# A change to a kernel

A Trainium2 kernel in Tile for eight cores. Each change is traced through the code before it is run; then its result is given, and at the end why.

## The inputs

From the reference program:

~~~python
D_MODEL = 1024
BATCH = 1
SEQ = 256
DEPTH = 2
CHUNK = 64
QBLK = 128
EPS = 1e-6
A_HEADS = 8
A_HEAD_DIM = 64
A_WIDTH = A_HEADS * A_HEAD_DIM
A_DECAY_LORA = 64
A_AAA_LORA = 64
A_GATE_LORA = 128
A_GN_EPS = 64e-5
A_DECAY_SCALE = 0.6065306597126334
A_SHIFT_COLS = 3 * A_WIDTH + A_DECAY_LORA + A_AAA_LORA + A_GATE_LORA
A_SPLIT_POINTS = (A_WIDTH, 2 * A_WIDTH, 3 * A_WIDTH, 3 * A_WIDTH + A_DECAY_LORA,
                  3 * A_WIDTH + A_DECAY_LORA + A_AAA_LORA)
B_HEADS = 8
B_HEAD_DIM = 64
B_WIDTH = B_HEADS * B_HEAD_DIM
C_HEADS = 4
C_QK_DIM = 64
C_V_DIM = 2 * C_QK_DIM
C_QK_COLS = C_HEADS * 2 * C_QK_DIM
C_WIDTH = C_HEADS * C_V_DIM
ROPE_THETA = 500000.0
C_ROT_DIMS = C_QK_DIM // 4
N_BRANCHES = 3
D_FF = 2816
CONV_WIDTH = 3
GROUP_POINTS = (A_SHIFT_COLS,
                A_SHIFT_COLS + 3 * B_WIDTH,
                A_SHIFT_COLS + 3 * B_WIDTH + 2 * C_QK_COLS + C_WIDTH)
IN_COLS = GROUP_POINTS[2] + N_BRANCHES * D_MODEL
def setup_float32(seed: int = 0) -> dict:
    key = jax.random.key(0)
    ks = iter(jax.random.split(key, 40))
    nrm = lambda shape, scale: scale * jax.random.normal(next(ks), shape, jnp.float32)
    L, D = DEPTH, D_MODEL
    return {
        'x': nrm((BATCH, SEQ, D), 1.0),
        'norm_mix_g': 1.0 + nrm((L, D), 0.02),
        'norm_ffn_g': 1.0 + nrm((L, D), 0.02),
        'w_in': nrm((L, D, IN_COLS), D ** -0.5),
        'rwkv_mu': jax.random.uniform(next(ks), (L, A_SHIFT_COLS), jnp.float32),
        'rwkv_w0': nrm((L, A_WIDTH), 0.5),
        'rwkv_w_up': nrm((L, A_DECAY_LORA, A_WIDTH), 0.5 * A_DECAY_LORA ** -0.5),
        'rwkv_a0': nrm((L, A_WIDTH), 0.5),
        'rwkv_a_up': nrm((L, A_AAA_LORA, A_WIDTH), 0.5 * A_AAA_LORA ** -0.5),
        'rwkv_g_up': nrm((L, A_GATE_LORA, A_WIDTH), A_GATE_LORA ** -0.5),
        'rwkv_k_k': 0.85 + nrm((L, A_WIDTH), 0.05),
        'rwkv_k_a': 1.0 + nrm((L, A_WIDTH), 0.05),
        'rwkv_r_k': nrm((L, A_HEADS, A_HEAD_DIM), 0.1),
        'rwkv_ln_w': 1.0 + nrm((L, A_WIDTH), 0.02),
        'rwkv_ln_b': nrm((L, A_WIDTH), 0.02),
        'diff_lambda': nrm((L, 4, C_QK_DIM), 0.1),
        'diff_subln_g': 1.0 + nrm((L, C_V_DIM), 0.02),
        'w_branch_a': nrm((L, A_WIDTH, D), A_WIDTH ** -0.5),
        'w_branch_b': nrm((L, B_WIDTH, D), B_WIDTH ** -0.5),
        'w_branch_c': nrm((L, C_WIDTH, D), C_WIDTH ** -0.5),
        'w_out': nrm((L, D, D), D ** -0.5),
        'ffn_w_up': nrm((L, D, 2 * D_FF), D ** -0.5),
        'ffn_conv_w': nrm((L, CONV_WIDTH, 2 * D_FF), CONV_WIDTH ** -0.5),
        'ffn_conv_b': nrm((L, 2 * D_FF), 0.02),
        'ffn_w_down': nrm((L, D_FF, D), D_FF ** -0.5),
        'norm_final_g': 1.0 + nrm((D,), 0.02),
    }
def setup_float32(seed=0):
    import zlib
    import numpy as np
    out = dict(_drawn_inputs(seed))
    spreads = {}
    factors = {'norm_ffn_g': 2.879,
     'rwkv_k_k': 8.0,
     'rwkv_ln_w': 7.148,
     'rwkv_ln_b': 6.401,
     'diff_lambda': 5.249,
     'diff_subln_g': 4.801,
     'ffn_conv_b': 2.954,
     'norm_final_g': 2.794}
    for name, (base, spread) in spreads.items():
        noise = np.random.default_rng([zlib.crc32(name.encode()), seed]).standard_normal(out[name].shape)
        drawn = base * np.exp(spread * noise) if base else spread * noise
        out[name] = __import__('jax').numpy.asarray(drawn.astype(out[name].dtype))
    for name, factor in factors.items():
        out[name] = (out[name] * factor).astype(out[name].dtype)
    return out
def setup_inputs():
    return {k: jnp.asarray(v).astype(jnp.bfloat16) for k, v in setup_float32(0).items()}
~~~

## The kernel

This version passes the check below. Parts that the changes do not touch are left out, as marked.

~~~python
from contextlib import ExitStack
import numpy as np
import ml_dtypes
import concourse.bass as bass
from concourse import mybir
F32 = mybir.dt.float32
BF = mybir.dt.bfloat16
ACTF = mybir.ActivationFunctionType
ALU = mybir.AluOpType
AX = mybir.AxisListType
ALL = ("core_a", "core_b", "hbm")
L = 2
KAP = 0.6065306597126334 / 2.0
NEG = -1.0e30
# ... lines 15 to 23 left out
def _consts():
    i = np.arange(128)
    eye = (i[:, None] == i[None, :]).astype(np.float32)
    ge = (i[:, None] >= i[None, :]).astype(np.float32)
    lt = (i[:, None] < i[None, :]).astype(np.float32)
    le = (i[:, None] <= i[None, :]).astype(np.float32)
    mid = (i <= 63).astype(np.float32)[:, None]
    cum = np.concatenate([le - mid, lt - mid], axis=1)
    rope = np.zeros((128, 128), np.float32)
    for m in range(2):
        for d in range(8):
            rope[m * 64 + d + 8, m * 64 + d] = -1.0
            rope[m * 64 + d, m * 64 + d + 8] = 1.0
# ... lines 37 to 40 left out
    for m in range(2):
        for b in range(2):
            cs[m * 64 + b * 8:m * 64 + b * 8 + 8] = np.cos(ang)
            sn[m * 64 + b * 8:m * 64 + b * 8 + 8] = np.sin(ang)
    rs_ = np.arange(128)
    rl = np.arange(256)
    negb = NEG * np.concatenate([((127 - rs_)[None, :] >= i[:, None]), ((255 - rl)[None, :] >= 128 + i[:, None])], axis=1).astype(np.float32)
    parts = [("eye", eye), ("ones", np.ones((128, 128), np.float32)), ("cum", cum), ("mar", np.concatenate([lt, le], axis=1)),
             ("rope", rope), ("cos", cs), ("sin", sn), ("negb", negb)]
# ... lines 50 to 54 left out
    tab = np.concatenate([a for _, a in parts], axis=1).astype(ml_dtypes.bfloat16)
    per = []
    for r in range(8):
# ... lines 58 to 61 left out
        per.append(np.concatenate([msk, cs[:, h * 128:h * 128 + 128], sn[:, h * 128:h * 128 + 128]], axis=1))
    per = np.stack(per).astype(ml_dtypes.bfloat16)
    return off, tab, per
# ... lines 65 to 68 left out
        pp = es.enter_context(tc.psum_pool(name="pp", bufs=1))
        _body(tc, nc, ins, outs[0], sb, pp, es)
def _body(tc, nc, ins, out, sb, pp, es):
    V, S, G, T, SP = nc.vector, nc.scalar, nc.gpsimd, nc.tensor, nc.sync
# ... lines 73 to 78 left out
    thalf = T.partition_id() % 2
    vhalf = V.partition_id() % 2
# ... lines 81 to 84 left out
    def sbt(shape, dt, name):
        cnt[0] += 1
        nb = int(np.prod(shape[1:])) * (4 if dt == F32 else 2)
        if name in ("xt", "xg0", "xsc", "of"):
            return sb.tile(shape, dt, name=f"{name}_{cnt[0]}", tag="big", bufs=3)
        if inlayer[0]:
            return sb.tile(shape, dt, name=f"{name}_{cnt[0]}", tag=name, bufs=NB.get(name, 1))
        return sb.tile(shape, dt, name=f"{name}_{cnt[0]}")
    alt = {"pj": 0, "pa": 0, "px": 0, "pb": 0}
    def ps(tag, shape=None, dt=F32):
        cnt[0] += 1
        shape = shape or [128, 256]
        full = [128, 512] if dt == F32 else [128, 1024]
        if tag in alt:
            alt[tag] ^= 1
            tag = f"{tag}{alt[tag]}"
        t = pp.tile(full, dt, name=f"{tag}_{cnt[0]}", tag=tag, bufs=1)
        n = int(np.prod(shape[1:]))
        v = t[0:shape[0], 0:n]
        if len(shape) == 3:
            v = v.rearrange("p (a b) -> p a b", a=shape[1])
        return v
    def mm(o, l, r, start, stop, **kw):
        return T.matmul(o, lhsT=l, rhs=r, start=start, stop=stop, **kw)
    NT = tab_np.shape[1]
    eye = sbt([128, 128], BF, "eye")
# ... lines 111 to 113 left out
    per = sbt([128, 512], BF, "per")
    def C(n):
        o, w = off[n]
        return tab[:, o:o + w]
    groups = {
# ... lines 119 to 126 left out
        "ck": (704, 128, 3840, "c"),
# ... lines 128 to 135 left out
    for l in range(L):
# ... lines 137 to 144 left out
        ws.append(w)
# ... lines 146 to 153 left out
    def load_win(l, names):
        src = ins["w_in"][l]
        for n in names:
# ... lines 157 to 159 left out
            elif mul == "c":
                sl = src[:, bass.ds(chead * 128 + base, wd)]
            else:
                sl = src[:, bass.ds(pid * mul + base, wd)]
# ... lines 164 to 171 left out
    def load_up(l, gs=(0, 1)):
        for g in gs:
            dma(out=ws[l].up[:, :, 352 * g:352 * g + 352],
                in_=ins["ffn_w_up"][l][:, bass.ds(pid * 352 + 2816 * g, 352)].rearrange("(k p) c -> p k c", p=128))
# ... lines 176 to 184 left out
    wup = sbt([128, L, 64], BF, "wup")
    aup = sbt([128, L, 64], BF, "aup")
    gup = sbt([128, L, 64], BF, "gup")
    lnw = sbt([128, L, 64], BF, "lnw")
    lnb = sbt([128, L, 64], BF, "lnb")
    dlam = sbt([128, L, 4, 64], BF, "dlam")
# ... lines 191 to 193 left out
    SP.dma_start(out=eye[:], in_=tab_d[:, 0:128])
    for tb in range(2):
        SP.dma_start(out=xt[:, tb, :], in_=ins["x"][0, tb * 128:(tb + 1) * 128, :])
    S.dma_start(out=prow[0:8, :], in_=ins["norm_mix_g"][0].rearrange("(k p) -> k p", p=128))
    for l in range(L):
        S.dma_start(out=prow[8 + 2 * l:10 + 2 * l, :], in_=ins["rwkv_mu"][l, 1536:1792].rearrange("(w c) -> w c", w=2))
    V.memset(wup[:], 0.0)
    G.dma_start(out=p64[:, 0:192].rearrange("l (g c) -> l g c", g=3),
                in_=ins["rwkv_mu"][:, 0:1536].rearrange("l (g c) -> l g c", g=3)[:, :, bass.ds(gpid * 64, 64)])
# ... lines 203 to 208 left out
    e1 = off["rope"][0]
    load_win(0, ("dd", "k", "r"))
    SP.dma_start(out=tab[:, 128:e1], in_=tab_d[:, 128:e1])
    load_win(0, ("ck", "cq"))
    SP.dma_start(out=tab[:, e1:], in_=tab_d[:, e1:])
    load_win(0, ("v", "qb", "kb", "vb", "cv"))
    SP.dma_start(out=per[:], in_=per_d[bass.ds(pid, 1), :, :].rearrange("o p c -> (o p) c"))
# ... lines 216 to 219 left out
    SP.dma_start(out=prow2[0:1, :], in_=ins["norm_mix_g"][1:2, bass.ds(pid * 128, 128)])
# ... lines 221 to 224 left out
    SP.dma_start(out=crow[0:6, :].rearrange("r (g c) -> r g c", g=2),
                 in_=ins["ffn_conv_w"][:, :, :].rearrange("l j (g c) -> (l j) g c", g=2)[:, :, bass.ds(pid * 352, 352)])
    SP.dma_start(out=crow[6:8, :].rearrange("r (g c) -> r g c", g=2),
                 in_=ins["ffn_conv_b"][:, :].rearrange("l (g c) -> l g c", g=2)[:, :, bass.ds(pid * 352, 352)])
    SP.dma_start(out=xsl[:], in_=ins["x"][0, :, bass.ds(pid * 128, 128)].rearrange("(b p) d -> p b d", p=128))
# ... lines 230 to 236 left out
    for n, shp in (("PB", [128, 256]), ("PK", [128, 256]), ("kq", [128, 256]), ("tdw", [128, 256]), ("th", [128, 2, 128]),
                   ("aum", [128, L, 2, 128]), ("PAR", [128, 2, 2, 128]),
                   ("ZT", [128, 128]), ("kBp", [128, 256]), ("rkk", [128, 256]), ("qr2", [128, 2, 128])):
# ... lines 240 to 255 left out
    fst = sbt([128, 1], F32, "fst")
    V.memset(fst[:], 0.0)
    vtz = sbt([128, 2, 128], BF, "vtz")
    V.memset(vtz[:], 0.0)
    md = [sbt([128, 4, 2, 128], BF, f"md{l}") for l in range(L)]
    for l in range(L):
# ... lines 262 to 264 left out
    for n, shp, dt in (("BC", [128, 8, 256], BF), ("A", [128, 8, 128], BF), ("M", [128, 8, 256], BF), ("X1", [128, 8, 256], BF),
# ... lines 266 to 268 left out
        dests.append(exs[n][:])
    exs["F0"], exs["F1"] = exs["BC"], exs["M"]
    cc = es.enter_context(tc.collective(replica_groups=[list(range(8))], shared_outs=dests, sems=14 * L))
# ... lines 272 to 280 left out
    def tr_small(dst, src, n):
        T.transpose(dst, src, eye[0:n, 0:n])
# ... lines 283 to 288 left out
        S.activation(out=dact[0:64, 0:1], in_=src[0:64], func=func)
# ... lines 290 to 298 left out
    for tb in range(2):
        S.activation(out=junk[:], in_=xt[:, tb, :], func=ACTF.Square, accum_out=ss0[:, tb:tb + 1])
    for k in range(8):
        p = ps(("px", "pb")[k % 2], [128, 256], BF)
        for tb in range(2):
            T.transpose(p[:, tb * 128:(tb + 1) * 128], xt[:, tb, k * 128:(k + 1) * 128], eye[:])
        V.tensor_scalar(out=xg0[:, k, :], in0=p, scalar1=pcol[:, k:k + 1], scalar2=None, op0=ALU.mult)
# ... lines 306 to 315 left out
    V.tensor_scalar(out=omu[:], in0=pcol[:, 14:18], scalar1=-1.0, scalar2=1.0, op0=ALU.mult, op1=ALU.add)
    okr = sbt([128, 4], F32, "okr")
    V.tensor_scalar(out=okr[:, 0:2], in0=p64c[:, 0:2], scalar1=-1.0, scalar2=1.0, op0=ALU.mult, op1=ALU.add)
    V.tensor_scalar(out=okr[0:64, 2:4], in0=p64c[0:64, 2:4], scalar1=-1.0, scalar2=1.0, op0=ALU.mult, op1=ALU.add)
# ... lines 320 to 328 left out
    def build_md(l, E, idx):
        for i in idx:
            n = 64 if i == 2 else 128
            for j in range(2):
                sc = mucol(l, i, j)
                if E is S:
                    S.activation(out=md[l][0:n, i, j, 0:n], in_=eye[0:n, 0:n], func=ACTF.Copy, scale=sc[0:n])
                else:
                    E.tensor_scalar(out=md[l][0:n, i, j, 0:n], in0=eye[0:n, 0:n], scalar1=sc[0:n], scalar2=None, op0=ALU.mult)
# ... lines 338 to 341 left out
    der = sbt([64, 5, L], F32, "der")
    V.tensor_scalar(out=der[:, 0, :], in0=p64c[0:64, 6:8], scalar1=-1.0, scalar2=None, op0=ALU.mult)
    V.tensor_scalar(out=der[:, 1, :], in0=p64c[0:64, 6:8], scalar1=0.5, scalar2=None, op0=ALU.mult)
    V.tensor_scalar(out=der[:, 2, :], in0=p64c[0:64, 4:6], scalar1=0.5, scalar2=None, op0=ALU.mult)
    V.tensor_scalar(out=der[:, 3, :], in0=p64c[0:64, 8:10], scalar1=0.5, scalar2=None, op0=ALU.mult)
    V.tensor_scalar(out=der[:, 4, :], in0=p64c[0:64, 8:10], scalar1=-0.5, scalar2=1.0, op0=ALU.mult, op1=ALU.add)
    rkc = sbt([128, L], BF, "rkc")
# ... lines 349 to 351 left out
    def make_rs(ss):
        ve = sbt([128, 2], F32, "ve0")
        V.tensor_scalar(out=ve[:], in0=ss, scalar1=1.0 / 1024.0, scalar2=1e-6, op0=ALU.mult, op1=ALU.add)
        vr = sbt([128, 2], F32, "vr0")
        G.tensor_tensor(out=vr[:], in0=ve[:], in1=mhalf[:], op=ALU.pow)
        return vr
# ... lines 358 to 360 left out
    def bc_rs(vr, name, bank="pb"):
        dgr = sbt([128, 2, 128], F32, "dgr")
        for tb in range(2):
            V.tensor_scalar(out=dgr[:, tb, :], in0=eye[:], scalar1=vr[:, tb:tb + 1], scalar2=None, op0=ALU.mult)
        p = ps(bank)
        T.matmul(p, lhsT=onesf[:], rhs=dgr[:].rearrange("p a b -> p (a b)"), start=True, stop=True)
        rs = sbt([128, 256], F32, name)
        S.copy(rs[:], p)
        return rs
    ssn = ss0
    guh = sbt([128, L, 64], BF, "guh")
    nlam, subgs = [], []
    subg = sbt([128, L], F32, "subg")
    nl = sbt([128, L], F32, "nl")
    pr = sbt([128, 2 * L, 64], F32, "pr")
    lsm = sbt([128, 2 * L], F32, "lsm")
    lex = sbt([128, L, 2], F32, "lex")
    def lam_pool():
        G.tensor_scalar(out=guh[:], in0=gup[:], scalar1=0.5, scalar2=None, op0=ALU.mult)
        d4 = dlam[:].rearrange("p l a c -> p (l a) c")
        G.tensor_tensor(out=pr[:], in0=d4[:, 0:4 * L:2, :], in1=d4[:, 1:4 * L:2, :], op=ALU.mult)
    def lam_pe():
        ppr2 = ps("pj0", [128, 6], BF)
        tr_small(ppr2, prow2[:, :], 6)
        V.tensor_copy(pcol[:, 8:14], ppr2)
    def lam_sum():
        V.tensor_reduce(out=lsm[:], in_=pr[:], axis=AX.X, op=ALU.add)
        S.activation(out=lex[:].rearrange("p l a -> p (l a)"), in_=lsm[:], func=ACTF.Exp)
    def lam_fin():
        V.tensor_tensor(out=nl[:], in0=lex[:, :, 1], in1=lex[:, :, 0], op=ALU.subtract)
        for l in range(L):
            linit = 0.8 - 0.6 * float(np.exp(-0.3 * l))
            V.tensor_scalar(out=nl[:, l:l + 1], in0=nl[:, l:l + 1], scalar1=-linit, scalar2=None, op0=ALU.add)
            V.tensor_scalar(out=subg[:, l:l + 1], in0=pcol[:, 12 + l:13 + l], scalar1=1.0 - linit, scalar2=None, op0=ALU.mult)
            nlam.append(nl[:, l:l + 1])
            subgs.append(subg[:, l:l + 1])
    def late_setup():
        xs = sbt([128, 256], F32, "xs")
        p = ps("pb", [128, 256], BF)
        for tb in range(2):
            T.transpose(p[:, tb * 128:(tb + 1) * 128], xsl[:, tb, :], eye[:])
        S.copy(xs[:], p)
        gfh = sbt([128, L], F32, "gfh")
# ... lines 404 to 409 left out
        for g in range(2):
            S.copy(cw[:, 3 * g:3 * g + 2, :], pc[:, 3 * g:3 * g + 2, :])
            S.copy(cw[0:96, 3 * g + 2, :], pc[0:96, 3 * g + 2, :])
        return xs, gfh, cw
    def dg_list(l):
        def one(j, t):
            fw = FT[t % 3][1]
            return lambda: V.tensor_scalar(out=dg[0:fw, j, t, 0:fw], in0=eye[0:fw, 0:fw], scalar1=cw[0:fw, t, l * 3 + j:l * 3 + j + 1], scalar2=None,
# ... lines 418 to 421 left out
    xall = xg0
    xs = None
    for l in range(L):
        w = ws[l]
        PAR, PB, PK, kq, tdw, ZT, th = [padded[n] for n in ("PAR", "PB", "PK", "kq", "tdw", "ZT", "th")]
        v2 = lambda t: t.rearrange("p (c t) -> p c t", c=2)
        lt, le, ml = C("mar")[:, 0:128], C("mar")[:, 128:256], None
        bc2 = lambda t: t.unsqueeze(1).to_broadcast([128, 2, 128])
# ... lines 430 to 438 left out
                return True
            return f
        def proj(c, pt, rhs, n=None):
            n = n or (lambda k: rhs[:, k, :])
            return [pmm(pt, w.win[:, k, c:c + 128], n(k), k == 0, k == 7) for k in range(8)]
        def run(fs):
            for f in fs:
                f()
        def mixmm(o, idx, b):
            mm(o, md[l][:, idx, 0, :], b[:, 0:256], True, False)
            mm(o, md[l][:, idx, 1, :], b[:, 1:257], False, True)
        def vbproj(c, pt):
            return [pmm(pt, xall[:, k, c * 128:(c + 1) * 128], w.win[:, k, 832:1024], k == 0, k == 7) for k in range(8)]
        if True:
            b0, b1, b2, b3 = mixbuf
            kBp, qr_, rkk = padded["kBp"], padded["qr2"], padded["rkk"]
            qB = b2
            pp0 = ps("pj0")
            pp1 = ps("pj1")
            def projh(c, pt, h):
                return [pmm(pt[:, HS[h]], w.win[:, k, c:c + 128], xall[:, k, HS[h]], k == 0, k == 7) for k in range(8)]
            fdd = projh(128, pp0, 0) + projh(0, pp1, 0) + projh(128, pp0, 1) + projh(0, pp1, 1)
            run(fdd[0:1])
            if l > 0:
                hold[0] = lastmm[0]
                load_win(l, ("cq", "v", "qb", "kb", "vb", "cv", "ga", "gb", "gc"))
                load_br(l)
                load_up(l)
            run(fdd[1:32])
            vr = make_rs(ssn[:])
            dgr = sbt([128, 2, 128], F32, "dgr")
            prs = ps("pb1")
            for tb in range(2):
                V.tensor_scalar(out=dgr[:, tb, :], in0=eye[:], scalar1=vr[:, tb:tb + 1], scalar2=None, op0=ALU.mult)
                mm(prs[:, HS[tb]], onesf[:], dgr[:, tb, :], True, True)
            rs = sbt([128, 256], F32, "rs")
            if l == 0:
# ... lines 476 to 485 stand in the diff
            for j in range(2):
                mm(paa, aum[:, l, j, :], b0[:, j:j + 256], j == 0, j == 1)
            S.activation(out=tdw[0:64, :], in_=pdw[0:64, :], func=ACTF.Tanh)
            tha = sbt([64, 256], BF, "tha")
# ... lines 490 to 496 stand in the diff
            S.activation(out=th[:, :, 0:64], in_=pz, func=ACTF.Tanh, scale=0.5)
# ... lines 498 to 508 stand in the diff
            km = sbt([64, 256], BF, "km")
            V.tensor_scalar(out=km[:], in0=tha[:], scalar1=der[:, 3, l:l + 1], scalar2=der[:, 4, l:l + 1], op0=ALU.mult, op1=ALU.add)
            ab = sbt([64, 256], BF, "ab")
            V.tensor_tensor(out=ab[:], in0=pk[0:64, :], in1=a1[:], op=ALU.mult)
            E1 = sbt([64, 256], BF, "E1")
            E1i = sbt([64, 256], BF, "E1i")
            E2 = sbt([64, 256], BF, "E2")
            S.activation(out=v2(E1i[:]), in_=pcum[:, :, 0:128], func=ACTF.Exp, scale=KAP)
            S.activation(out=v2(E2[:]), in_=pcum[:, :, 128:256], func=ACTF.Exp, scale=-KAP)
            S.activation(out=v2(E1[:]), in_=pcum[:, :, 0:128], func=ACTF.Exp, scale=-KAP)
            fd0 = sbt([64, 1], F32, "fd0")
            S.copy(fd0[:], pcum[:, 0, 127:128])
            pn = ps("pa1", [128, 2])
            for c in range(2):
                mm(pn[:, c:c + 1], kq[:, c * 128:(c + 1) * 128], C("ones")[:, 0:1], True, True)
            V.tensor_tensor(out=PB[0:64, :], in0=ab[:], in1=E1i[:], op=ALU.mult)
            V.scalar_tensor_tensor(out=PAR[0:64, :, 0, :], in0=v2(pk[0:64, :]), scalar=der[:, 0, l:l + 1], in1=v2(E2[:]), op0=ALU.mult, op1=ALU.mult)
            pvk = ps("pj1", [128, 2, 256])
# ... lines 527 to 553 stand in the diff
            G.tensor_tensor(out=raq[:], in0=cqs[:], in1=per[:, 256:384], op=ALU.mult)
            for k in range(6, 8):
                G.tensor_tensor(out=xsc[:, k, :], in0=xall[:, k, :], in1=rs[:], op=ALU.mult)
            plc0 = ps("pa1", [128, 128], BF)
            plc1 = ps("pj0", [128, 128], BF)
# ... lines 559 to 567 stand in the diff
            mm(prq, C("rope"), cqs[:], True, True)
            fd = sbt([64, 1], F32, "fd")
# ... lines 570 to 577 stand in the diff
                mm(pq[:, 1, :], P[c], Pt[c], True, True)
                if i < 5:
                    mm(pq[:, 0, :], Pt[c], P[c], True, True)
                sq[c] = pq
            def evac(i, c):
                nq = sbt([128, 2, 128], BF, "nq")
                ev = V.tensor_copy if c == 0 else S.copy
                if i < 5:
                    ev(nq[:], sq[c])
                else:
                    ev(nq[:, 1, :], sq[c][:, 1, :])
                P[c], Pt[c] = nq[:, 0, :], nq[:, 1, :]
            Ts = [None]
            def tcopy():
                t_ = sbt([128, 2, 128], BF, "Ts")
                S.copy(t_[:], Tp)
                Ts[0] = t_
            def tmul():
                for c in range(2):
                    mm(Tp[:, c, :], P[c], Ts[0][:, c, :], False, True, skip_group_check=True)
            square(0, 0)
            square(0, 1)
# ... lines 600 to 617 stand in the diff
                G.tensor_tensor(out=qr_[m * 64:(m + 1) * 64, m, :], in0=raq[m * 64:(m + 1) * 64, :], in1=rbq[m * 64:(m + 1) * 64, :], op=ALU.add)
# ... lines 619 to 632 stand in the diff
            V.tensor_tensor(out=PK[0:64, :], in0=kp[:], in1=E1i[:], op=ALU.mult)
            V.tensor_tensor(out=kBp[64:128, ::-1], in0=pqk[64:128, :], in1=rs[64:128, :], op=ALU.mult)
            pv = ps("px0", [128, 2, 64])
            for c in range(2):
                for j in range(2):
                    mm(pv[:, c, :], b2[:, c * 128 + j:c * 128 + j + 128], md[l][:, 2, j, 0:64], j == 0, j == 1)
            square(3, 0)
            square(3, 1)
            tmul()
            vt = vtz[:, :, 0:64]
            S.copy(vt, pv)
            p2 = ps("px1", [128, 2, 128])
            for c in range(2):
                mm(p2[:, c, :], PK[:, c * 128:(c + 1) * 128], PAR[:, c, 0, :], True, True)
            pcs = ps("pb0", [128, 2, 256])
# ... lines 648 to 653 stand in the diff
            LMK = sbt([128, 2, 128], BF, "LMK")
            V.tensor_tensor(out=LMK[:], in0=p2, in1=bc2(lt), op=ALU.mult)
            square(4, 0)
            square(4, 1)
            tmul()
# ... lines 659 to 672 stand in the diff
            mm(pR[:, 128:192], PAR[:, 1, 0, :], eye[:, 0:64], True, True)
            Rs = sbt([128, 192], BF, "Rs")
            square(5, 0)
# ... lines 676 to 682 stand in the diff
            for c in range(2):
                mm(p2r[:, 2 + c, :], PB[:, c * 128:(c + 1) * 128], PAR[:, c, 1, :], True, True)
            if l == 0:
                lam_sum()
# ... lines 687 to 738 stand in the diff
            mm(po0, LMKr[:, 0, :], vt[:, 0, :], True, False)
            mm(po0, LMBr[:, 0, :], U0[:], False, True)
# ... lines 741 to 762 stand in the diff
            V.tensor_scalar(out=om[:, 1:386], in0=omt[:, 1:386], scalar1=-0.5, scalar2=0.5, op0=ALU.mult, op1=ALU.add)
# ... lines 764 to 790 stand in the diff
            G.tensor_tensor(out=vsr[:], in0=s3[:], in1=mhalf[:, 0:1], op=ALU.pow)
            ABt = sbt([128, 3, 128], BF, "ABt")
            V.tensor_tensor(out=ABt[:, 0, ::-1], in0=Rb[:, 0:128], in1=Rb[:, 1:129], op=ALU.subtract)
            V.tensor_tensor(out=ABt[:, 1:3, :].rearrange("p a b -> p (a b)")[:, ::-1], in0=Rb[:, 129:385], in1=Rb[:, 130:386], op=ALU.subtract)
            for c in range(2):
                V.bn_aggr(out=mv[:, c, :], in_=st6[:, c, :])
            ve = sbt([128, 2], F32, "ve")
# ... lines 798 to 819 stand in the diff
            pay_i = V.tensor_scalar(out=payb[:, 0:128], in0=pyc, scalar1=subgs[l], scalar2=None, op0=ALU.mult)
            w1 = sbt([128, 2, 64], F32, "w1")
            b1_ = sbt([128, 2, 64], F32, "b1")
            for c in range(2):
                V.scalar_tensor_tensor(out=b1_[:, c, :], in0=vt[:, c, :], scalar=gb_[:, c, 64:65], in1=lnb[:, l, :], op0=ALU.mult, op1=ALU.add)
            b2_ = sbt([128, 2, 64], F32, "b2")
            G.tensor_tensor(out=b2_[:], in0=b1_[:], in1=gb_[:, :, 0:64], op=ALU.mult)
            V.tensor_tensor(out=w1[:], in0=gb_[:, :, 0:64], in1=lnw[:, l, :].unsqueeze(1).to_broadcast([128, 2, 64]), op=ALU.mult)
            y = sbt([128, 2, 64], BF, "y")
# ... lines 829 to 838 stand in the diff
            S.copy(payb[:, 128:256], pob)
            for c in range(2):
                V.scalar_tensor_tensor(out=y[:, c, :], in0=t1[:, c, :], scalar=vrg[:, c:c + 1], in1=b2_[:, c, :], op0=ALU.mult, op1=ALU.add)
            exBC = bcast("BC", payb[:], l)
            py = ps("pa0", [128, 128], BF)
            T.transpose(py, y[:].rearrange("p c v -> p (c v)"), eye[:])
            payA = sbt([128, 128], BF, "payA")
            V.tensor_copy(payA[:], py)
            exA = bcast("A", payA[:], l)
            run(fgt[4:16])
            gts = []
            for gi in range(3):
                if gi == 2:
                    pgt = ps("pj0")
                    run(proj(1280, pgt, xsc))
                else:
                    pgt = pgg[:, gi, :]
                gt_ = sbt([128, 256], BF, "gt")
                S.activation(out=gt_[:], in_=pgt, func=ACTF.Tanh, scale=0.5)
                gts.append(gt_)
            if l == 0:
                xs, gfh, cw = late_setup()
            xsg = sbt([128, 256], F32, "xsg")
            G.tensor_scalar(out=xsg[:], in0=xs[:], scalar1=pcol[:, 9 + l:10 + l], scalar2=None, op0=ALU.mult)
            pmC = ps("px0")
            for h in range(4):
                i_ = mm(pmC.rearrange("p (a t) -> p a t", a=2), w.wc[:, h, :], exBC[:, 2 * h:2 * h + 2, 0:128], h == 0, h == 3)
                if h == 0:
                    hold[0] = i_
                    load_dn(l, (0,))
            mC = sbt([128, 256], F32, "mC")
            V.scalar_tensor_tensor(out=mC[:], in0=gts[2][:], scalar=1.0, in1=pmC, op0=ALU.add, op1=ALU.mult)
            mB = sbt([128, 256], F32, "mB")
            for i in range(2):
                pmB = ps(("pb0", "pb1")[i], [128, 128])
                for h in range(8):
                    mm(pmB, w.wb[64 * i:64 * i + 64, h, :], exBC[64 * i:64 * i + 64, h, 128:256], h == 0, h == 7)
# ... lines 876 to 889 left out
            preload(ACTF.Silu, paym[:, 0:1])
# ... lines 891 to 893 left out
            run(dgs[0:10])
# ... lines 895 to 905 left out
            def stats(xsv, n, filler=()):
                sqs = sbt([128, 256], BF, "sqs")
                pst = ps("pb0", [128, 2])
                for tb in range(2):
                    S.activation(out=sqs[:, HS[tb]], in_=xsv[:, HS[tb]], func=ACTF.Square)
                    mm(pst[:, tb:tb + 1], sqs[:, HS[tb]], C("ones")[:, 0:1], True, True)
                run(filler[0:3])
                stp = sbt([128, 2], F32, "stp")
                V.tensor_copy(stp[:], pst)
                run(filler[3:])
                st_ = bcast(n, stp[:], l)
                ss = sbt([128, 2], F32, "ss")
                V.tensor_reduce(out=ss[:], in_=st_[:].rearrange("p r t -> p t r"), axis=AX.X, op=ALU.add)
# ... lines 919 to 921 left out
            gn = pcol[:, 8:9] if l + 1 < L else pcol[:, 11:12]
            xs1g = sbt([128, 256], F32, "xsg")
            pus = {}
            def up(t, gi, bank, h=None, kr=(0, 8)):
# ... lines 926 to 930 left out
                for k in range(*kr):
# ... lines 932 to 935 left out
                    if l + 1 < L and t == 0 and gi == 0 and k == 0 and h == 0:
# ... lines 937 to 948 left out
            def silu(t):
                fw = FT[t][1]
                sl_ = sbt([128, 256], BF, "sl")
                S.activation(out=sl_[0:fw, :], in_=pcv[t, 0][0:fw, :], func=ACTF.Silu, bias=cw[0:fw, t, 6 + l:7 + l])
# ... lines 953 to 969 left out
            up(0, 0, "pj0", 0)
            up(0, 1, "pj1", 0)
            up(0, 0, "pj0", 1)
            up(0, 1, "pj1", 1)
            vr1 = make_rs(ss1[:])
            G.tensor_scalar(out=xs1g[:], in0=xs1[:], scalar1=gn, scalar2=None, op0=ALU.mult)
            rs1 = bc_rs(vr1, "rs", "px1")
            up(1, 0, "pb0")
# ... lines 978 to 981 left out
            up(1, 1, "pb1")
# ... lines 983 to 989 left out
            exF[0] = glu(0)
            uev(1, 1)
            conv(1, 1, "pa0")
            uev(2, 0)
            up(2, 1, "px1", 0)
            pus21 = [pus[2, 1]]
            conv(2, 0, "pa1")
            silu(2)
            exF[1] = glu(1)
            pus21.append(ps("pb0"))
            for k in range(8):
                mm(pus21[1][0:96, HS[1]], w.up[:, k, 608:704], x1[:, k, HS[1]], k == 0, k == 7)
            for h in range(2):
                V.tensor_tensor(out=ubuf[5][0:96, 2 + 128 * h:130 + 128 * h], in0=pus21[h][0:96, HS[h]], in1=rs1[0:96, HS[h]], op=ALU.mult)
            fw = FT[2][1]
            act2 = sbt([128, 256], BF, "act2")
            for h in range(2):
                pc2 = ps(("pa0", "pb1")[h], [128, 128])
                for j in range(3):
                    mm(pc2[0:fw, :], dg[0:fw, j, 5, 0:fw], ubuf[5][0:fw, j + 128 * h:j + 128 * h + 128], j == 0, j == 2)
                i_ = V.scalar_tensor_tensor(out=act2[0:fw, HS[h]], in0=pc2[0:fw, :], scalar=cw[0:fw, 5, 6 + l:7 + l], in1=acts[2][0:fw, HS[h]],
                                            op0=ALU.add, op1=ALU.mult)
                exF2 = bcast("F2", act2[0:fw, HS[h]], l, h)
            if l + 1 < L:
                hold[0] = i_
                load_win(l + 1, ("ck",))
                preload(ACTF.Exp, act2[0:96, 0:1])
            pds = [ps("pj0", [128, 128]), ps("pj1", [128, 128])]
            def down(t, h):
                src = exF2 if t == 2 else exF[t]
                for r in range(8):
                    mm(pds[h], w.dn[0:FT[t][1], t, r, :], src[:, r, HS[h]], t == 0 and r == 0, t == 2 and r == 7)
            payx2 = sbt([128, 256], BF, "payx")
            xs = sbt([128, 256], F32, "xs")
            down(0, 0)
            down(0, 1)
            for h in range(2):
                down(1, h)
# ... lines 1028 to 1039 stand in the diff
                xall = x2
    of = sbt([128, 2, 1024], BF, "of")
    xf = sbt([128, 2, 1024], BF, "of")
    vr = make_rs(ssn[:])
    for tb in range(2):
        for q in range(2):
            p = ps(("pa0", "pa1", "px0", "px1")[2 * tb + q], [128, 4, 128], BF)
            for k in range(4):
                T.transpose(p[:, k, :], x2[:, 4 * q + k, HS[tb]], eye[:])
            (V.tensor_copy if q else S.copy)(xf[:, tb, 512 * q:512 * q + 512], p.rearrange("p a b -> p (a b)"))
    for tb in range(2):
        for q in range(2):
            sl = slice(512 * q, 512 * q + 512)
            V.tensor_scalar(out=of[:, tb, sl], in0=xf[:, tb, sl], scalar1=vr[:, tb:tb + 1], scalar2=None, op0=ALU.mult)
            (S if q else SP).dma_start(out=out[0, tb * 128:(tb + 1) * 128, sl], in_=of[:, tb, sl])
~~~

## The check

Each version is built for the chip and then run in the instruction-level simulator with its race detector on. The run must end, and the outputs must be finite and agree with the reference within bounds. A version can fail by a data race, a semaphore race, a deadlock, NaN or inf, wrong values, a read of memory that it has not written, or a refusal by the build. The simulator fills memory that was never written with NaN and refuses most reads of bytes that still belong to an earlier tile. Tile gives a tile its slot at its first write; tiles of one tag take their slots in the order in which the code first writes them, while other ready work may be reordered; a deadlock over slots is found when the kernel is built. The race detector takes semaphore waits and drains, with what follows from them, as order. Queue order serves between TensorE's matmuls and transposes, except in the row-tile case below; on another engine it does not order a compute instruction's write after an earlier compute instruction's read, whatever the distance. It also counts as data races, when nothing orders them, two engines on one PSUM bank and 32-partition quadrant, reads included; two matmuls from different row tiles of one tiling mode into one bank and quadrant; and two Pool instructions in which different Q7 cores both read or both write the same 16 partitions, the cores being counted from each operand's start partition. A wait on an engine's compute instruction covers its earlier compute instructions. Most reads of SBUF or PSUM bytes last written under another tensor's name are refused, padding included.

## Change 1, to the kernel above

~~~diff
--- before.py
+++ after.py
@@ -476,10 +476,12 @@
                 build_md(0, G, (2, 3))
             pck = ps("pb0")
             fck = proj(704, pck, xall)
-            run(fck[0:4])
+            run(fck)
             S.copy(rs[:], prs)
             V.tensor_tensor(out=b0[:, 1:257], in0=pp0, in1=rs[:], op=ALU.mult)
             V.tensor_tensor(out=b1[:, 1:257], in0=pp1, in1=rs[:], op=ALU.mult)
+            ck = sbt([128, 256], BF, "ck")
+            V.tensor_tensor(out=ck[:], in0=pck, in1=rs[:], op=ALU.mult)
             pdw = ps("pa0")
             mixmm(pdw, 0, b0)
             paa = ps("pa1")
@@ -490,7 +492,6 @@
             S.activation(out=tha[:], in_=paa[0:64, :], func=ACTF.Tanh, scale=0.5, bias=der[:, 2, l:l + 1])
             pk = ps("px1")
             mixmm(pk, 1, b1)
-            run(fck[4:5])
             pz = ps("pa0", [128, 2, 64])
             for c in range(2):
                 mm(pz[:, c, :], tdw[:, c * 128:(c + 1) * 128], wup[:, l, :], True, True)
@@ -498,11 +499,15 @@
             pcum_ = ps("px0", [128, 2, 256])
             mm(pcum_, C("ones"), C("cum").unsqueeze(1).to_broadcast([128, 2, 256]), True, True)
             pcum = pcum_[0:64]
-            run(fck[5:8])
+            pcq = ps("pj0", [128, 128])
+            fcq = proj(576, pcq, None, lambda k: xall[:, k, bass.ds(thalf * 128, 128)])
+            run(fcq[0:4])
             for c in range(2):
                 mm(pcum_[:, c, :], th[:, c, :], C("cum"), False, True, skip_group_check=True)
-            pcq = ps("pj0", [128, 128])
-            run(proj(576, pcq, None, lambda k: xall[:, k, bass.ds(thalf * 128, 128)]))
+            prkq = ps("pb0", [128, 384])
+            prk, prq = prkq[:, 0:256], prkq[:, 256:384]
+            mm(prk, C("rope"), ck[:], True, True)
+            run(fcq[4:8])
             S.activation(out=kq[0:64, :], in_=pk[0:64, :], func=ACTF.Square, scale=k_k(l))
             a1 = sbt([64, 256], BF, "a1")
             V.tensor_scalar(out=a1[:], in0=tha[:], scalar1=der[:, 1, l:l + 1], scalar2=der[:, 1, l:l + 1], op0=ALU.mult, op1=ALU.add)
@@ -527,27 +532,27 @@
             pvq, pqk = pvk[:, 0, :], pvk[:, 1, :]
             fvq = proj(384, pvq, xall)
             fkb = proj(448, pqk, xall)
-            run(fvq[0:4])
+            run(fvq)
             p1 = ps("pa0", [128, 2, 128])
             for c in range(2):
                 mm(p1[:, c, :], PB[:, c * 128:(c + 1) * 128], PAR[:, c, 0, :], True, True)
-            ck = sbt([128, 256], BF, "ck")
-            V.tensor_tensor(out=ck[:], in0=pck, in1=rs[:], op=ALU.mult)
             n2m = sbt([128, 2], F32, "n2m")
             V.tensor_scalar(out=n2m[:], in0=pn, scalar1=1e-24, scalar2=None, op0=ALU.max)
             n2r = sbt([128, 2], F32, "n2r")
             V.reciprocal(n2r[:], n2m[:])
+            cqs = sbt([128, 128], BF, "cqs")
+            V.tensor_tensor(out=cqs[:], in0=pcq, in1=rs[:, bass.ds(vhalf * 128, 128)], op=ALU.mult)
+            rbk = sbt([128, 256], BF, "rbk")
+            V.tensor_tensor(out=rbk[:], in0=prk, in1=C("sin"), op=ALU.mult)
             xsc = sbt([128, 8, 256], BF, "xsc")
             rak = sbt([128, 256], BF, "rak")
             raq = sbt([128, 128], BF, "raq")
             rsb = sbt([64, 256], BF, "rsb")
             S.copy(rsb[:], pk[64:128, :])
-            run(fvq[4:7])
+            run(fkb[0:7])
             LMB = sbt([128, 2, 128], BF, "LMB")
             for c in range(2):
                 V.scalar_tensor_tensor(out=LMB[:, c, :], in0=p1[:, c, :], scalar=n2r[:, c:c + 1], in1=lt, op0=ALU.mult, op1=ALU.mult)
-            cqs = sbt([128, 128], BF, "cqs")
-            V.tensor_tensor(out=cqs[:], in0=pcq, in1=rs[:, bass.ds(vhalf * 128, 128)], op=ALU.mult)
             for k in range(6):
                 G.tensor_tensor(out=xsc[:, k, :], in0=xall[:, k, :], in1=rs[:], op=ALU.mult)
             G.tensor_tensor(out=rak[:], in0=ck[:], in1=C("cos"), op=ALU.mult)
@@ -559,9 +564,7 @@
             lc = sbt([128, 2, 128], BF, "lc")
             P, Pt = [lc[:, 0, :], lc[:, 1, :]], [LMB[:, 0, :], LMB[:, 1, :]]
             T.transpose(plc0, LMB[:, 0, :], eye[:])
-            prkq = ps("pb0", [128, 384])
-            prk, prq = prkq[:, 0:256], prkq[:, 256:384]
-            mm(prk, C("rope"), ck[:], True, True)
+            run(fkb[7:8])
             T.transpose(plc1, LMB[:, 1, :], eye[:])
             V.tensor_copy(lc[:, 0, :], plc0)
             S.copy(lc[:, 1, :], plc1)
@@ -570,8 +573,6 @@
             V.tensor_tensor(out=fd[:], in0=pcum[:, 1, 128:129], in1=fd0[:], op=ALU.subtract)
             kp = sbt([64, 256], BF, "kp")
             V.tensor_tensor(out=kp[:], in0=pk[0:64, :], in1=km[:], op=ALU.mult)
-            run(fvq[7:8])
-            run(fkb[0:1])
             sq = [None, None]
             def square(i, c):
                 pq = ps(("pa0", "pa1")[c], [128, 2, 128])
@@ -600,18 +601,23 @@
             Tp = ps("pj0", [128, 2, 128])
             mm(Tp, eye[:], eye[:].unsqueeze(1).to_broadcast([128, 2, 128]), True, False)
             mm(Tp, eye[:], LMB[:], False, True)
-            run(fkb[1:3])
+            pvb = ps("pb1", [128, 2, 192])
+            fvb = vbproj(0, pvb[:, 0, :]) + vbproj(1, pvb[:, 1, :])
             evac(0, 0)
             evac(0, 1)
             tcopy()
-            rbk = sbt([128, 256], BF, "rbk")
-            V.tensor_tensor(out=rbk[:], in0=prk, in1=C("sin"), op=ALU.mult)
-            rbq = sbt([128, 128], BF, "rbq")
-            V.tensor_tensor(out=rbq[:], in0=prq, in1=per[:, 384:512], op=ALU.mult)
+            V.tensor_tensor(out=b2[:, 1:257], in0=pvq, in1=rs[:], op=ALU.mult)
             square(1, 0)
             square(1, 1)
             tmul()
-            run(fkb[3:5])
+            run(fvb[0:3])
+            evac(1, 0)
+            evac(1, 1)
+            tcopy()
+            S.activation(out=fst[0:64, :], in_=fd[:], func=ACTF.Exp, scale=KAP)
+            rbq = sbt([128, 128], BF, "rbq")
+            V.tensor_tensor(out=rbq[:], in0=prq, in1=per[:, 384:512], op=ALU.mult)
+            V.tensor_tensor(out=PAR[0:64, :, 1, :], in0=v2(rsb[:]), in1=v2(E1[:]), op=ALU.mult)
             kr_ = sbt([128, 256], BF, "ro")
             G.tensor_tensor(out=kr_[:], in0=rak[:], in1=rbk[:], op=ALU.add)
             for m in range(2):
@@ -619,14 +625,10 @@
             G.tensor_tensor(out=rkk[0:64, :], in0=rsb[:], in1=kp[:], op=ALU.mult)
             if l == 0:
                 lam_pool()
-            evac(1, 0)
-            evac(1, 1)
-            tcopy()
-            V.tensor_tensor(out=b2[:, 1:257], in0=pvq, in1=rs[:], op=ALU.mult)
             square(2, 0)
             square(2, 1)
             tmul()
-            run(fkb[5:8])
+            run(fvb[3:6])
             evac(2, 0)
             evac(2, 1)
             tcopy()
@@ -648,6 +650,7 @@
             def score(m):
                 mm(pcs[:, m, :], eye[:], per[:, 0:256], True, False)
                 mm(pcs[:, m, :], qr_[:, m, :], kr_[:], False, True)
+            score(0)
             evac(3, 0)
             evac(3, 1)
             tcopy()
@@ -659,14 +662,14 @@
             pbt = ps("pj1", [128, 2, 128], BF)
             T.transpose(pbt[:, 0, :], PB[:, 0:128], eye[:])
             T.transpose(pbt[:, 1, :], PK[:, 0:128], eye[:])
-            pvb = ps("pb1", [128, 2, 192])
-            fvb = vbproj(0, pvb[:, 0, :]) + vbproj(1, pvb[:, 1, :])
-            run(fvb[0:3])
+            score(1)
             bt = sbt([128, 2, 128], BF, "bt")
             evac(4, 0)
             evac(4, 1)
             tcopy()
-            V.tensor_tensor(out=PAR[0:64, :, 1, :], in0=v2(rsb[:]), in1=v2(E1[:]), op=ALU.mult)
+            nm = sbt([128, 2], F32, "nm")
+            nmx = sbt([128, 2], F32, "nmx")
+            V.tensor_reduce(out=nm[:, 0:1], in_=pcs[:, 0, :], axis=AX.X, op=ALU.max)
             pR = ps("px0", [128, 192])
             for c in range(2):
                 mm(pR[:, c * 64:c * 64 + 64], LMK[:, c, :], vt[:, c, :], True, True)
@@ -676,7 +679,7 @@
             square(5, 1)
             tmul()
             S.copy(Rs[:], pR)
-            score(0)
+            S.copy(bt[:], pbt)
             p2r = ps("px1", [128, 4, 128])
             for c in range(2):
                 mm(p2r[:, c, :], PK[:, c * 128:(c + 1) * 128], PAR[:, c, 1, :], True, True)
@@ -687,52 +690,55 @@
             evac(5, 0)
             evac(5, 1)
             tcopy()
-            S.copy(bt[:], pbt)
-            nm = sbt([128, 2], F32, "nm")
-            nmx = sbt([128, 2], F32, "nmx")
+            V.tensor_reduce(out=nm[:, 1:2], in_=pcs[:, 1, :], axis=AX.X, op=ALU.max)
+            V.tensor_scalar(out=nmx[:], in0=nm[:], scalar1=-0.125, scalar2=None, op0=ALU.mult)
             pR2 = ps("px0", [128, 192])
             mm(pR2, eye[:], Rs[:], True, True)
             mm(pR2[:, 0:64], Pt[0], Rs[:, 0:64], False, True, skip_group_check=True)
             mm(pR2[:, 64:192], Pt[1], Rs[:, 64:192], False, True, skip_group_check=True)
-            score(1)
-            V.tensor_reduce(out=nm[:], in_=pcs, axis=AX.X, op=ALU.max)
-            V.tensor_scalar(out=nmx[:], in0=nm[:], scalar1=-0.125, scalar2=None, op0=ALU.mult)
             Rp = sbt([128, 192], BF, "Rp")
             S.copy(Rp[:], pR2)
-            pz_ = ps("pj1", [128, 384])
-            mm(pz_, eye[:], C("negb"), True, True)
-            mm(pz_[:, 0:128], qB[:, 1:129], kBp[:, 128:256], False, True, skip_group_check=True)
+            run(fvb[6:9])
             Tf = Ts[0]
             pU0 = ps("pj0", [128, 64])
             mm(pU0, Tf[:, 0, :], Rp[:, 0:64], True, True)
             pzt = ps("pa1", [128, 128])
             mm(pzt, Rp[:, 64:192], Tf[:, 1, :], True, True)
-            mm(pz_[:, 128:384], qB[:, 129:257], kBp[:], False, True, skip_group_check=True)
+            pz_ = ps("pj1", [128, 384])
+            mm(pz_, eye[:], C("negb"), True, True)
             pS = ps("pa0", [128, 64])
             mm(pS, bt[:, 1, :], vt[:, 0, :], True, False)
-            U0 = sbt([128, 64], BF, "U0")
-            V.tensor_scalar(out=U0[:], in0=pU0, scalar1=n2r[:, 0:1], scalar2=None, op0=ALU.mult)
             LMBr = sbt([128, 2, 128], BF, "LMBr")
             LMKr = sbt([128, 2, 128], BF, "LMKr")
             V.tensor_tensor(out=LMBr[:], in0=p2r[:, 2:4, :], in1=bc2(le), op=ALU.mult)
-            S.activation(out=fst[0:64, :], in_=fd[:], func=ACTF.Exp, scale=KAP)
+            U0 = sbt([128, 64], BF, "U0")
+            V.tensor_scalar(out=U0[:], in0=pU0, scalar1=n2r[:, 0:1], scalar2=None, op0=ALU.mult)
+            V.tensor_tensor(out=LMKr[:], in0=p2r[:, 0:2, :], in1=bc2(le), op=ALU.mult)
+            sums = sbt([128, 2], F32, "sums")
+            es_ = []
+            def soft(m):
+                e_ = sbt([128, 256], BF, "e")
+                S.activation(out=e_[:], in_=pcs[:, m, :], func=ACTF.Exp, scale=0.125, bias=nmx[:, m:m + 1], accum_out=sums[:, m:m + 1])
+                es_.append(e_)
+            soft(0)
             S.copy(ZT[0:64, :], pzt[64:128, :])
+            soft(1)
+            mm(pz_[:, 0:128], qB[:, 1:129], kBp[:, 128:256], False, True, skip_group_check=True)
+            mm(pz_[:, 128:384], qB[:, 129:257], kBp[:], False, True, skip_group_check=True)
             mm(pS, bt[:, 0, :], U0[:], False, True)
             pU1 = ps("pj0", [128, 64])
             mm(pU1, Tf[:, 1, :], Rp[:, 64:128], True, False)
-            run(fvb[3:8])
+            run(fvb[9:13])
             S0 = sbt([128, 64], BF, "S0")
             V.tensor_scalar(out=S0[:], in0=pS, scalar1=fst[:], scalar2=None, op0=ALU.mult)
-            sums = sbt([128, 2], F32, "sums")
-            es_ = []
-            for m in range(2):
-                e_ = sbt([128, 256], BF, "e")
-                S.activation(out=e_[:], in_=pcs[:, m, :], func=ACTF.Exp, scale=0.125, bias=nmx[:, m:m + 1], accum_out=sums[:, m:m + 1])
-                es_.append(e_)
             S.activation(out=omt[:, 1:129], in_=pz_[:, 0:128], func=ACTF.Tanh, scale=0.0625)
             S.activation(out=omt[:, 130:386], in_=pz_[:, 128:384], func=ACTF.Tanh, scale=0.0625)
-            V.tensor_tensor(out=LMKr[:], in0=p2r[:, 0:2, :], in1=bc2(le), op=ALU.mult)
             mm(pU1, ZT[:], S0[:], False, True)
+            if l == 0:
+                lam_pe()
+                lam_fin()
+            rc = sbt([128, 1], F32, "rc")
+            V.reciprocal(rc[:], sums[:, 1:2])
             U1 = sbt([128, 64], BF, "U1")
             V.tensor_scalar(out=U1[:], in0=pU1, scalar1=n2r[:, 1:2], scalar2=None, op0=ALU.mult)
             po0 = ps("pa1", [128, 64])
@@ -741,22 +747,14 @@
             po1 = ps("px0", [128, 64])
             mm(po1, LMKr[:, 1, :], vt[:, 1, :], True, False)
             mm(po1, PAR[:, 1, 1, :], S0[:], False, False)
-            run(fvb[8:14])
             mm(po1, LMBr[:, 1, :], U1[:], False, True)
-            if l == 0:
-                lam_pe()
             po = [po0, po1]
-            if l == 0:
-                lam_fin()
-            rc = sbt([128, 1], F32, "rc")
-            V.reciprocal(rc[:], sums[:, 1:2])
+            run(fvb[13:16])
             st6 = sbt([128, 2, 6], F32, "st6")
             mv = sbt([128, 2, 2], F32, "mv")
             qn = sbt([128, 1], F32, "qn")
+            V.scalar_tensor_tensor(out=qn[:], in0=sums[:, 0:1], scalar=nlam[l], in1=rc[:], op0=ALU.mult, op1=ALU.mult)
             V.bn_stats(out=st6[:, 0, :], in_=po[0])
-            V.scalar_tensor_tensor(out=qn[:], in0=sums[:, 0:1], scalar=nlam[l], in1=rc[:], op0=ALU.mult, op1=ALU.mult)
-            s2 = sbt([128, 1], F32, "s2")
-            V.scalar_tensor_tensor(out=s2[:], in0=sums[:, 0:1], scalar=1e-6, in1=sums[:, 0:1], op0=ALU.mult, op1=ALU.mult)
             At = sbt([128, 256], BF, "At")
             V.scalar_tensor_tensor(out=At[:], in0=es_[1][:], scalar=qn[:], in1=es_[0][:], op0=ALU.mult, op1=ALU.add)
             om = sbt([128, 386], F32, "om")
@@ -764,27 +762,27 @@
             V.bn_stats(out=st6[:, 1, :], in_=po[1])
             V.tensor_tensor_scan(out=Rb[:, 1:386], data0=om[:, 1:386], data1=sep[:, 1:386], initial=1.0, op0=ALU.mult, op1=ALU.add)
             vbc = sbt([128, 2, 192], BF, "vbc")
-            run(fvb[14:16])
+            for c in range(2):
+                S.activation(out=vbc[:, c, :], in_=pvb[:, c, :], func=ACTF.Copy, scale=vr[:, c:c + 1])
+            pdgl = ps("px1")
+            fdg = proj(256, pdgl, xsc)
+            run(fdg[0:3])
             pat = ps("pb0", [128, 2, 128], BF)
             for c in range(2):
                 T.transpose(pat[:, c, :], At[:, c * 128:(c + 1) * 128], eye[:])
-            for c in range(2):
-                S.activation(out=vbc[:, c, :], in_=pvb[:, c, :], func=ACTF.Copy, scale=vr[:, c:c + 1])
+            run(fdg[3:6])
             ATs = sbt([128, 2, 128], BF, "ATs")
             S.copy(ATs[:], pat)
-            pdgl = ps("px1")
-            fdg = proj(256, pdgl, xsc)
-            run(fdg[0:4])
             poc = ps("pb0", [128, 128])
             for c in range(2):
                 mm(poc, ATs[:, c, :], vbc[:, c, 64:192], c == 0, c == 1)
-            run(fdg[4:8])
+            run(fdg[6:8])
             osq = sbt([128, 128], BF, "osq")
             ms = sbt([128, 1], F32, "ms")
             S.activation(out=osq[:], in_=poc, func=ACTF.Square, scale=128.0 ** -0.5, accum_out=ms[:])
             S.copy(b3[:, 1:257], pdgl)
-            pdg = ps("pj0")
-            mixmm(pdg, 3, b3)
+            s2 = sbt([128, 1], F32, "s2")
+            V.scalar_tensor_tensor(out=s2[:], in0=sums[:, 0:1], scalar=1e-6, in1=sums[:, 0:1], op0=ALU.mult, op1=ALU.mult)
             s3 = sbt([128, 1], F32, "s3")
             V.tensor_tensor(out=s3[:], in0=s2[:], in1=ms[:], op=ALU.add)
             vsr = sbt([128, 1], F32, "vsr")
@@ -798,22 +796,28 @@
             V.tensor_scalar(out=ve[:], in0=mv[:, :, 1], scalar1=64e-5, scalar2=None, op0=ALU.add)
             vrg = sbt([128, 2], F32, "vrg")
             G.tensor_tensor(out=vrg[:], in0=ve[:], in1=mhalf[:, 0:2], op=ALU.pow)
-            sgt = sbt([128, 256], BF, "sgt")
-            S.activation(out=sgt[:], in_=pdg, func=ACTF.Tanh, scale=0.5)
-            oy = sbt([128, 128], BF, "oy")
-            S.activation(out=oy[:], in_=poc, func=ACTF.Copy, scale=vsr[:])
+            pdg = ps("pj0")
+            mixmm(pdg, 3, b3)
             pab = ps("pj1", [128, 3, 128], BF)
             for c in range(3):
                 T.transpose(pab[:, c, :], ABt[:, c, :], eye[:])
+            sgt = sbt([128, 256], BF, "sgt")
+            S.activation(out=sgt[:], in_=pdg, func=ACTF.Tanh, scale=0.5)
+            AB = sbt([128, 3, 128], BF, "AB")
+            S.copy(AB[:], pab)
+            oy = sbt([128, 128], BF, "oy")
+            S.activation(out=oy[:], in_=poc, func=ACTF.Copy, scale=vsr[:])
             pg = ps("pa0", [128, 2, 66])
             for c in range(2):
                 mm(pg[:, c, 0:64], sgt[:, c * 128:(c + 1) * 128], guh[:, l, :], True, False)
                 mm(pg[:, c, 0:64], C("ones"), guh[:, l, :], False, True)
                 mm(pg[:, c, 64:65], rkk[:, c * 128:(c + 1) * 128], rkc[:, l:l + 1], True, True)
+            pob = ps("pj1", [128, 128])
+            mm(pob[0:64, :], vbc[:, 0, 0:64], AB[:, 0, :], True, True)
+            mm(pob[64:128, :], vbc[:, 0, 0:64], AB[:, 1, :], True, False)
+            mm(pob[64:128, :], vbc[:, 1, 0:64], AB[:, 2, :], False, True)
             pyc = ps("pb1", [128, 128], BF)
             T.transpose(pyc, oy[:], eye[:])
-            AB = sbt([128, 3, 128], BF, "AB")
-            S.copy(AB[:], pab)
             gb_ = sbt([128, 2, 66], F32, "gb")
             S.copy(gb_[:, :, 0:65], pg[:, :, 0:65])
             payb = sbt([128, 256], BF, "payb")
@@ -829,10 +833,6 @@
             t1 = sbt([128, 2, 64], F32, "t1")
             for c in range(2):
                 V.scalar_tensor_tensor(out=t1[:, c, :], in0=po[c], scalar=mv[:, c, 0:1], in1=w1[:, c, :], op0=ALU.subtract, op1=ALU.mult)
-            pob = ps("pj1", [128, 128])
-            mm(pob[0:64, :], vbc[:, 0, 0:64], AB[:, 0, :], True, True)
-            mm(pob[64:128, :], vbc[:, 0, 0:64], AB[:, 1, :], True, False)
-            mm(pob[64:128, :], vbc[:, 1, 0:64], AB[:, 2, :], False, True)
             pgg = ps("px1", [128, 2, 256])
             fgt = proj(1024, pgg[:, 0, :], xsc) + proj(1152, pgg[:, 1, :], xsc)
             run(fgt[0:4])
@@ -1028,12 +1028,9 @@
                 down(2, h)
                 def nxs():
                     V.tensor_tensor(out=xs[:, HS[h]], in0=pds[h], in1=xs1[:, HS[h]], op=ALU.add)
-                if l + 1 == L:
-                    nxs()
+                nxs()
                 V.scalar_tensor_tensor(out=payx2[:, HS[h]], in0=pds[h], scalar=gn, in1=xs1g[:, HS[h]], op0=ALU.mult, op1=ALU.add)
                 x2 = bcast("X2", payx2[:, HS[h]], l, h)
-                if l + 1 < L:
-                    nxs()
             ssn = stats(xs[:], "S2")
             if l + 1 < L:
                 warm(3, payx2[:])
~~~

### Trace

1. Hunks in diff order.
 - `fck` runs whole, and `ck` is evacuated right after `b1` (pb0).
 - `fck[4:5]` goes.
 - `pcq` (pj0) is split as `fcq[0:4]`/`[4:8]`, and `prkq` (pb0) and `mm(prk…)` move up.
 - `fvq` runs whole, then `fkb[0:7]` (pj1); `cqs` and `rbk` move up.
 - `fkb[7:8]` sits before the `plc1` transpose.
 - `pvb` (pb1) moves up beside `Tp`; `b2`, `fst` and `PAR[:, :, 1, :]` move up, `rbq` moves down.
 - `score(0)`, `score(1)`, `nm`, `bt` and `soft` move up (pb0, pj1).
 - `pz_` (pj1) moves down; `lam_pe`/`lam_fin` (pj0) move before `U1`.
 - `fdg` (px1), `pdg` (pj0), `AB` and `pob` (pj1) are reordered; `s2` moves down.
 - `nxs()` always comes before `payx2`.

2. Matmul counts. `fck` runs 8 of 8. `fcq` runs 4+4. `fvq` runs 8. `fkb` runs 7+1. `fvb` runs 3+3+3+4+3 = 16. `fdg` runs 3+3+2. Every k from 0 to 7 occurs once, and each evacuation follows its last: `ck` after `run(fck)`, `cqs` after `run(fcq[4:8])`, `b2` after `run(fvq)`, `vbc` after `run(fvb[13:16])`, `b3` after `run(fdg[6:8])`. `kBp` follows `fkb[7:8]`. No partial sum is read.

3. Do starts in shared banks clear an open group? The Trainium skill's PSUM page says a first matmul clears written bits over the whole 2 KiB bank for the quadrants written, but leaves data.
 - pj1: `pvk` is 2×256 fp32, one bank. `fkb[0]` starts only after `fvq[7]`, so pvq is finished; its values stay for `b2`.
 - pb1: `fvb[8]` starts the second half inside `run(fvb[6:9])`, after `fvb[7]`.
 - pb0: `prk` is closed by `True, True` before `prq` starts; 256+128 = 384 columns.
 - pb0 again: `score(0)` ends with stop before `score(1)` starts, and `pcs` fills 512 columns.
 - px0: `mm(pcum_[:, c, :], th…, False, True)` follows the `ones` start, with only pj0 matmuls between.
 No open group loses its bits.

4. Bank succession, each tag having `bufs=1`. For each new tile, the old tile's last reader is looked up.
 - pb0: `pck` is read by `ck`, then `prkq`; `rbk` and `rbq` read it before `pcs`; `soft(0)`/`soft(1)` read `pcs` before `pat`; `ATs` before `poc`.
 - pb1: `prs` is read by `S.copy(rs[:], prs)`, then `pvb`; `vbc` precedes `pyc`.
 - pj1: `pp1` by `b1`; `pvk` by `b2` and `kBp`; `pbt` by `S.copy(bt[:], pbt)`; `pz_` by the two `omt` activations; `pab` by `S.copy(AB[:], pab)`, now before `pob`.
 - px1: `pk` by `rsb`, `kp`, `PAR`; `p2` by `LMK`; `p2r` by `LMBr`/`LMKr`, before `pdgl`; `b3` before `pgg`.
 - px0: `fd` is taken from `pcum` before `pv`; then `vt`, `Rs`, `Rp` precede `pR`, `pR2`, `po1`.
 - pa0/pa1: each square is evacuated first; `pzt` is read by `ZT` before `po0`; `pS` by `S0` before `pg`.
 - pj0: `cqs` precedes `plc1`; `lc[:, 1, :]` precedes `Tp`; `tcopy()` precedes `pU0`; `U0` precedes `pU1`. One exception remains, next.

5. At l = 0, `lam_pe()` now follows `mm(pU1, ZT[:], S0[:], False, True)` and precedes the `U1` line that reads `pU1`. `ppr2 = ps("pj0", …)` wants the one pj0 slot. Does the transpose wait for a reader that waits for the transpose? `U1` needs only `pU1`, whose two matmuls come earlier, and `n2r`, written long before. It reads neither `pcol`, `nl` nor `subg`. On VectorE the copy `V.tensor_copy(pcol[:, 8:14], ppr2)` is not ready until the transpose is placed, while `U1` is ready, and ready work may be reordered. So `U1` goes first, the slot is released, and the transpose follows. There is no dependency cycle; only strict code order on VectorE would make one. At l = 1 the block is skipped. The next pj0 tile, `pdg`, comes after both.

6. Do the lambda values arrive? `lam_pool` writes `pr` before `lam_sum`; `lam_fin` appends to `nlam` before `qn` uses `nlam[l]`. `subgs[l]` is used much later. The list index is present at l = 0 and 1.

7. Moved reads in SBUF.
 - `rope` reads `ck`, written just above it. `rak` reads the same tile.
 - `rbk` uses `prk` and `C("sin")`; `prq` is written after `cqs`, and `rbq` reads it later.
 - `PAR[0:64, :, 1, :]` needs `rsb` (ScalarE copy) and `E1`, both earlier; its readers `p2r` and `po1` come later.
 - `fst` needs `fd`, written before the squares; `S0` follows it.
 - `score(0)` needs `qr_` and `kr_`, both written by G in the lines after `rbq`, before `square(2,0)`. That precedes `score(0)`.
 - `soft(m)` needs `nmx`, formed after both `tensor_reduce` calls, columns 0:1 and 1:2.
 - `rc` reads `sums[:, 1:2]` after `soft(1)`; `s2` still precedes `s3`.
 - `pob` needs `vbc` and `AB`, both written.
 Every name is written first, under its own name.

8. Could an early score make a loop through G? The Pool work before it uses `xall`, `rs`, `ck`, `cqs`, `rbk`, `rbq`, `rsb`, `kp` and `dlam`, among others. None needs a later PE result. PE merely waits.

9. Engine pairs in one bank. `b2` on VectorE reads pj1 after the last `fkb`; `nm[:, 0:1]` reads pb0 after `score(1)`; `soft(0)` on ScalarE follows VectorE's second reduce in the code. Each pair touches one tile, so the tile dependencies become semaphores, across disjoint columns too. The Pool instructions keep their relative order and start partitions.

10. Accumulation with gaps. `pz_` starts with `negb`, and the two `False, True` matmuls come later. pj1 has no other writer between. `pU1`, `pS` and `po1` each keep their bank until stop. Values match the earlier arithmetic.

11. Operands. `tensor_reduce` on `pcs[:, 0, :]` gives [128,1]; VectorE takes one PSUM input in `rbk`, `rbq`, `ck` and `cqs`. No G instruction gets PSUM. Shapes and dtypes are otherwise as before, and no new SBUF tag appears.

12. Final hunk. `nxs()` runs at once, with the current `h`. It reads `pds[h]` after `down(2, h)` and writes `xs[:, HS[h]]`; `payx2` does not read `xs`. The `stats` call still follows. The order of the two reads of one bank on one engine makes no difference.

13. Weighing: no certain fault was found. The riskiest new access is the `ppr2` write into pj0 ahead of `pU1`'s reader; it is closed by `V.tensor_scalar(out=U1[:], in0=pU1, scalar1=n2r[:, 1:2]…)`, which depends on nothing that `lam_pe` makes. If the forecast is wrong, a slot deadlock at that place is the likeliest failure. The version is expected to pass.

Verdict before the run: it passes the check (chance of passing: 80 in 100).

### Result

The version deadlocked.

~~~text
concourse.bass_interp.DeadlockException: Deadlock detected!
Tile pj0_196_720 (needed by I-721, InstMatmult from kernel.py::282) is waiting for a slot of tag 'pj0' of pool 'pp' (bufs=1); all of that tag's slots are held by pj0_194_709.
If the tiles on a line above must be live at the same time, raise bufs= for their tag or give some of them another tag.
Core 0, ins I-722, InstTensorCopy from kernel.py::385 deadlocked waiting for instruction I-721, InstMatmult from kernel.py::282 to complete in instruction I-722
Core 0, ins I-723, InstTensorTensor from kernel.py::390 deadlocked waiting for instruction I-722, InstTensorCopy from kernel.py::385 to start in instruction I-723
Core 0, ins I-724, InstTensorScalarPtr from kernel.py::393 deadlocked waiting for instruction I-723, InstTensorTensor from kernel.py::390 to complete in instruction I-724
Core 0, ins I-725, InstTensorScalarPtr from kernel.py::394 deadlocked waiting for instruction I-722, InstTensorCopy from kernel.py::385 to complete in instruction I-725
Core 0, ins I-725, InstTensorScalarPtr from kernel.py::394 deadlocked waiting for instruction I-724, InstTensorScalarPtr from kernel.py::393 to start in instruction I-725
Core 0, ins I-726, InstTensorScalarPtr from kernel.py::393 deadlocked waiting for instruction I-723, InstTensorTensor from kernel.py::390 to complete in instruction I-726
Core 0, ins I-726, InstTensorScalarPtr from kernel.py::393 deadlocked waiting for instruction I-725, InstTensorScalarPtr from kernel.py::394 to start in instruction I-726
Core 0, ins I-727, InstTensorScalarPtr from kernel.py::394 deadlocked waiting for instruction I-722, InstTensorCopy from kernel.py::385 to complete in instruction I-727
Core 0, ins I-727, InstTensorScalarPtr from kernel.py::394 deadlocked waiting for instruction I-726, InstTensorScalarPtr from kernel.py::393 to start in instruction I-727
Core 0, ins I-729, InstReciprocal from kernels/tile_own_
~~~

## Trying a fix

Step 5 of the trace saw this spot but wrongly cleared it. Tile `pj0_196_720`, wanted by I-721 (the transpose in `tr_small`), is `ppr2`. Its holder `pj0_194_709` is `pU1`: only `S0` takes a count between them. The moved `lam_pe()` sets it off, standing before the `U1` line, the only reader of `pU1`. I-722 (the copy into `pcol`) waits for I-721, and I-723 to I-727 of `lam_fin` wait for it or for one another, partly only "to start", so VectorE keeps code order. `U1` stands behind them and cannot free the slot. The message is cut at I-729, the reciprocal. One repair is to put `U1` ahead of `lam_pe()`. Moving the block just below `U1` keeps it ahead of `qn` and earlier than before the change; another bank would need its own succession argument.

~~~diff
--- before.py
+++ after.py
@@ -735,11 +735,11 @@
             S.activation(out=omt[:, 130:386], in_=pz_[:, 128:384], func=ACTF.Tanh, scale=0.0625)
             mm(pU1, ZT[:], S0[:], False, True)
-            if l == 0:
-                lam_pe()
-                lam_fin()
             rc = sbt([128, 1], F32, "rc")
             V.reciprocal(rc[:], sums[:, 1:2])
             U1 = sbt([128, 64], BF, "U1")
             V.tensor_scalar(out=U1[:], in0=pU1, scalar1=n2r[:, 1:2], scalar2=None, op0=ALU.mult)
+            if l == 0:
+                lam_pe()
+                lam_fin()
             po0 = ps("pa1", [128, 64])
             mm(po0, LMKr[:, 0, :], vt[:, 0, :], True, False)
~~~

`U1` now reads `pU1` before `ppr2` takes pj0, and needs only finished matmuls and `n2r`, so the slot is released. The copy into `pcol` releases `ppr2` before `pdg`, and `nlam` is filled before `qn`. The other moved PSUM tiles have each old reader ahead of the new first write in code. What remains is a second fault hidden behind the build stop, perhaps among left-out lines or in the race detector; it weighs little. Chance of passing: 85 in 100.

The patched version passed the check.

The run confirms that the deadlock is gone and that the simulator's check passes; the patched version was not run on a chip. The patch removes the cycle itself. It gives up only the block's place ahead of `rc` and `U1`; at l = 0 the `ppr2` transpose follows `U1`. Taking `ppr2` from `px1`, where `p2r`'s readers are already written earlier, looks possible but is untried. No run tested the other hunks singly.

## Why change 1 failed

Code order held among these VectorE instructions: the message's "to start" waits show it for I-722 to I-727. The wait of `U1` itself lies beyond the cut in the message; that it stands behind them is inferred, and the patched run bears it out. The one slot of `pj0` comes from `bufs=1` in the code. A new tile's reader written ahead of the old tile's last reader on that engine therefore closed a cycle here. Before the change, `U1` stood ahead of `lam_pe()`, which protected these lines.

On a chip. The build stops while the instructions are being ordered, so no program exists and nothing reaches a chip.

The trace in hindsight. Step 5 found the exact place and asked the right question, then closed it wrongly: "ready work may be reordered. So `U1` goes first". That other ready work may be reordered is a permission, not a promise that `U1` overtakes the copy. Absence of a data dependency was taken as absence of an order. The step even wrote "only strict code order on VectorE would make one" and left that case unresolved. Step 13 repeated the error by naming the `U1` line as the closure, though it rightly named a slot deadlock there as the likeliest failure.

The printed code was enough to raise the alarm: one slot for `pj0`, its new tile requested before the old tile's last reader, and a VectorE copy of the new tile written ahead of that reader on the same engine. Step 4 had already flagged this as the one exception in its list. No second fault showed: the patched version passed with only this order changed.

To carry over. When a moved block first writes a tile of a tag whose slots are all held, check that the last reader of the old tile whose slot it needs is written before it in code, above all when the new tile's reader is on that same engine; do not count on the scheduler to move the old reader ahead.
